# A change to a kernel

A Trainium2 kernel in raw Bass. Each change is traced through the code before it is run; then its result is given, and at the end why.

## The inputs

From the reference program:

~~~python
D_MODEL = 1024
BATCH = 1
SEQ = 512
DEPTH = 1
DEC_BATCH = 8
DEC_SEQ = 1
PAST_LEN = 4096
PAGE_SIZE = 128
N_META = 16
RWKV_WIDTH = D_MODEL // 2
RWKV_HEAD_DIM = 64
RWKV_HEADS = RWKV_WIDTH // RWKV_HEAD_DIM
DECAY_LORA = 64
AAA_LORA = 64
GATE_LORA = 128
SHIFT_WIDTH = 3 * RWKV_WIDTH + DECAY_LORA + AAA_LORA + GATE_LORA
LNX_EPS = 64e-5
RET_WIDTH = D_MODEL // 2
RET_HEADS = 4
RET_KEY_DIM = RET_WIDTH // RET_HEADS
RET_VAL_DIM = RET_WIDTH // RET_HEADS
RET_CHUNK = 128
ROPE_BASE = 10000.0
IN_WIDTH = SHIFT_WIDTH + 4 * RET_WIDTH + 2 * D_MODEL
N_GROUPS = 4
EXPERTS_PER_GROUP = 4
N_EXPERTS = N_GROUPS * EXPERTS_PER_GROUP
TOP_K = 2
EXPERT_FF = 256
RMS_EPS = 1e-6
kernel_name = "rwkv7_retention_hier_moe_step"
F32 = jnp.float32
_drawn_inputs = setup_inputs
def setup_inputs(seed: int = 0) -> dict:
    key = jax.random.key(seed)
    ks = jax.random.split(key, 40)
    n = lambda i, shape, s: jax.random.normal(ks[i], shape, F32) * s
    L = DEPTH
    return {
        'x_prompt': n(0, (BATCH, SEQ, D_MODEL), 1.0),
        'x_sample': n(1, (DEC_BATCH, DEC_SEQ, D_MODEL), 1.0),
        'state_wkv': n(2, (L, DEC_BATCH, RWKV_HEADS, RWKV_HEAD_DIM, RWKV_HEAD_DIM), 1.0),
        'state_shift': n(3, (L, DEC_BATCH, SHIFT_WIDTH), 1.0),
        'state_ret': n(4, (L, DEC_BATCH, RET_HEADS, RET_KEY_DIM, RET_VAL_DIM), 0.5),
        'meta_tokens': n(5, (N_META, D_MODEL), 1.0),
        'norm1_g': 1.0 + n(6, (L, D_MODEL), 0.05),
        'w_in': n(7, (L, D_MODEL, IN_WIDTH), D_MODEL ** -0.5),
        'shift_mu': jax.random.uniform(ks[8], (L, SHIFT_WIDTH), F32),
        'decay_w0': jax.random.uniform(ks[9], (L, RWKV_WIDTH), F32, -6.0, 1.0),
        'decay_up': n(10, (L, DECAY_LORA, RWKV_WIDTH), 0.1),
        'aaa_a0': n(11, (L, RWKV_WIDTH), 0.1),
        'aaa_up': n(12, (L, AAA_LORA, RWKV_WIDTH), 0.5 * AAA_LORA ** -0.5),
        'gate_up': n(13, (L, GATE_LORA, RWKV_WIDTH), GATE_LORA ** -0.5),
        'k_k': 0.85 + n(14, (L, RWKV_WIDTH), 0.05),
        'k_a': 1.0 + n(15, (L, RWKV_WIDTH), 0.05),
        'r_k': n(16, (L, RWKV_HEADS, RWKV_HEAD_DIM), 0.1),
        'lnx_w': 1.0 + n(17, (L, RWKV_WIDTH), 0.05),
        'lnx_b': n(18, (L, RWKV_WIDTH), 0.01),
        'w_branch_a': n(19, (L, RWKV_WIDTH, D_MODEL), RWKV_WIDTH ** -0.5),
        'w_branch_b': n(20, (L, RET_WIDTH, D_MODEL), RET_WIDTH ** -0.5),
        'w_out': n(21, (L, D_MODEL, D_MODEL), D_MODEL ** -0.5),
        'norm2_g': 1.0 + n(22, (L, D_MODEL), 0.05),
        'router_group_w': n(23, (L, D_MODEL, N_GROUPS), D_MODEL ** -0.5),
        'router_group_b': n(24, (L, N_GROUPS), 0.01),
        'router_expert_w': n(25, (L, D_MODEL, N_EXPERTS), D_MODEL ** -0.5),
        'router_expert_b': n(26, (L, N_EXPERTS), 0.01),
        'expert_w_gate': n(27, (L, N_EXPERTS, D_MODEL, EXPERT_FF), D_MODEL ** -0.5),
        'expert_w_up': n(28, (L, N_EXPERTS, D_MODEL, EXPERT_FF), D_MODEL ** -0.5),
        'expert_w_down': n(29, (L, N_EXPERTS, EXPERT_FF, D_MODEL), EXPERT_FF ** -0.5),
        'final_norm_g': 1.0 + n(30, (D_MODEL,), 0.05),
    }
def setup_inputs(seed=0):
    import zlib
    import numpy as np
    out = dict(_drawn_inputs(seed))
    spreads = {}
    factors = {'lnx_b': 5.41, 'router_group_b': 7.312, 'router_expert_b': 8.0}
    for name, (base, spread) in spreads.items():
        noise = np.random.default_rng([zlib.crc32(name.encode()), seed]).standard_normal(out[name].shape)
        drawn = base * np.exp(spread * noise) if base else spread * noise
        out[name] = jnp.asarray(drawn.astype(out[name].dtype))
    for name, factor in factors.items():
        out[name] = (out[name] * factor).astype(out[name].dtype)
    return out
~~~

## The kernel

This version passes the check below. Parts that the changes do not touch are left out, as marked.

~~~python
import math
from contextlib import ExitStack
import numpy as np
import concourse.bass as bass
from concourse import mybir
F32 = mybir.dt.float32
I32 = mybir.dt.int32
BF16 = mybir.dt.bfloat16
ALU = mybir.AluOpType
ACT = mybir.ActivationFunctionType
AX = mybir.AxisListType
P = 128
D = 1024
KD = D // P
META, SEQ, NB = 16, 512, 8
TP = META + SEQ
T = TP + NB
HT = T // 2
PAST = 4096
NP = 4
RH = 4
C = 64
CHUNKS = [(c * C, min(C, TP - c * C)) for c in range((TP + C - 1) // C)]
LEVELS = [1, 2, 4, 8, 16, 32]
DECAY = math.exp(-0.5)
EPS = 1e-6
LNX_EPS = 64e-5
NE, NG, EPG, FF = 16, 4, 4, 256
SLOTS = P
TT = (T + P - 1) // P
LASTT = T - (TT - 1) * P
ROUNDS = (T + SLOTS - 1) // SLOTS
ROWS = NE * SLOTS
SHIFT_TILES = 14
RET0, GA0, GB0 = 14, 30, 38
VEC = {}
# ... lines 37 to 41 left out
NVEC = _n
CON = {}
# ... lines 44 to 50 left out
NCON = _n
NKEEP = CON["perm"][0]
def constants():
    t = np.zeros((P, NCON), np.float32)
    def put(name, a):
        o, w = CON[name]
        a = np.asarray(a, np.float32).reshape(a.shape[0], -1)
        t[:a.shape[0], o:o + w] = a
# ... lines 59 to 80 left out
    def half(b, r, c):
        return (r // (2 * b) == c // (2 * b)) & (r // b % 2 == 1) & (c // b % 2 == 0)
# ... lines 83 to 92 left out
GAMMA = [float(1.0 - 2.0 ** (-5.0 - h)) for h in range(RH)]
RB = []
for _h in range(RH):
    for _r in range(2):
        _js = [j for j in range(TT) if j * P < (_r + 1) * (TP // 2)]
        for _j in _js:
            _i0 = max(_r * (TP // 2), _j * P)
            RB.append((_h, _r, _j, _i0, (_r + 1) * (TP // 2), _j == _js[0], _j == _js[-1]))
def order():
    s = [("j_norm", 0, 0), ("j_norm", 0, 1)]
    def proj(m):
        return [("j_proj", m, 0), ("j_proj", m, 1)]
    for j in range(12):
        s += proj(RET0 + j)
        if 1 <= j <= 8:
            s += [("j_rope", j - 1, 0), ("j_rope", j - 1, 1)]
    s += [("j_vt", t) for t in range(TT)] + [("j_kt", t) for t in range(TT)]
    for h in range(RH):
        s += [("rs_v", h), ("j_proj", RET0 + 12 + h, 0), ("rs_a", h), ("j_proj", RET0 + 12 + h, 1), ("rs_b", h)]
    s += [("j_ros", h) for h in range(RH)] + [("j_rst", h) for h in range(RH)]
# ... lines 113 to 117 left out
    for n, m in enumerate([12, 13, 4, 5, 6, 7, 0, 1, 2, 3, 8, 9, 10, 11]):
# ... lines 119 to 131 left out
        if 8 <= n <= 11:
            s += [("bon_in", n - 8)]
    fill = []
    for m in range(8):
        for st in proj(GB0 + m):
            fill += [("pre", st), st]
        fill += [("j_bb", m, 0), ("j_bb", m, 1)]
    for m in range(8):
        for st in proj(GA0 + m):
            fill += [("pre", st), st]
    def take(n=1):
        out, fill[:] = fill[:n], fill[n:]
        return out
    def whole():
        return take() if fill and fill[0][0] != "pre" and fill[0][0] == "j_proj" else []
    for p in range(NP):
        s += [("j_bon", p, 0), ("j_bon", p, 1)]
    small = []
    for p in range(NP):
        small += [("sm_in", p), ("j_sk", p), ("j_sv", p), ("sm_y", p), ("j_sy", p)]
    mean0 = [("j_mean", p, 0) for p in range(NP)]
    var0 = [("j_var", p, 0) for p in range(NP)]
    s += [("wk_prep", 0)] + take(6)
    for c, (_, w) in enumerate(CHUNKS):
        s += [("wk_a", c)] + take(2)
        if c + 1 < len(CHUNKS):
            s += [("wk_prep", c + 1)]
        for b in LEVELS[1:]:
            if b < w:
                s += [("wk_x", c, b)] + take(1) + [("wk_t", c, b)] + take(1)
        s += whole()
        if c >= 1:
            for _ in range(3):
                if small:
                    s.append(small.pop(0))
        if c == 6:
            s += mean0
        if c == 7:
            s += var0
        s += [("wk_r", c)] + take(1) + [("wk_sa", c)] + take(1) + [("wk_s", c)]
    s += whole() + small
    ba = [("j_ba", m, 0) for m in range(8)]
    for p in range(NP):
        s += [("j_mean", p, 1)] + take(3) + whole()
    s += fill[:]
    fill[:] = []
    s += ba[0:4] + [("j_var", p, 1) for p in range(NP)] + ba[4:]
    s += [("j_ba", m, 1) for m in range(8)]
    s += [("j_out", m, 0) for m in range(8)] + [("j_out", m, 1) for m in range(8)]
    return s
STEPS = order()
JOBS = {s: n for n, s in enumerate([s for s in STEPS if s[0].startswith("j_")])}
KINDS = {"j_proj": "in", "j_bb": "bb", "j_ba": "ba", "j_out": "out"}
WTILES = []
# ... lines 186 to 188 left out
    elif _s[0] in ("j_ba", "j_out"):
        WTILES.append((_s[0], _s[1], (_s[2],)))
WIDX = {(k, m, h): n for n, (k, m, hs) in enumerate(WTILES) for h in hs}
NW = 3
def bank_of(step):
    return JOBS[step] % 2
def hybrid_step(nc, I, O):
    with ExitStack() as ctx:
        E = ctx.enter_context
        sem_names = set()
        def sem(name):
            assert name not in sem_names
            sem_names.add(name)
            return E(nc.semaphore(name))
        NARENA = 52300
        arena = E(nc.sbuf_tensor("arena", [P, NARENA], F32))
# ... lines 205 to 225 left out
        ret_o = at(RH * T, RH, T)
# ... lines 227 to 243 left out
        v_f = at(NP * T, NP, T)
# ... lines 245 to 255 left out
        ep = at(2 * NP * (C + 1), 2, NP, C + 1)
        en = at(NP * C, NP, C)
        ar = at(2 * NP * 2 * C, 2, NP, 2, C)
        bk = at(2 * 2 * NP * C, 2, 2, NP, C)
        bkp = at(2 * NP * C, 2, NP, C)
        tp = at(2 * NP * C, 2, NP, C)
        ab = at(NP * 2 * C, NP, 2, C)
        kq = at(NP * 2 * C, NP, 2, C)
# ... lines 264 to 267 left out
        st = at(2 * NP * C, 2, NP, C)
# ... lines 269 to 280 left out
        shd = at(SHIFT_TILES * NB, SHIFT_TILES, NB)
        def cc(name, *dims, rows=P):
            o, w = CON[name]
            a = con[0:rows, o:o + w] if o < NKEEP else con1[0:rows, o - NKEEP:o - NKEEP + w]
            if len(dims) == 2:
                return a.rearrange("p (a b) -> p a b", a=dims[0])
            if len(dims) == 3:
                return a.rearrange("p (a b c) -> p a b c", a=dims[0], b=dims[1])
            return a
        def vv(name, i):
            o = VEC[name] + i
            return vec[:, o:o + 1]
        ident, bones, ones, perm = cc("ident"), cc("bones"), cc("ones"), cc("perm")
        psum = E(nc.psum_tensor("psum", [P, 4096], F32))
        def bank(b, n=512, rows=P):
            return psum[0:rows, 512 * b:512 * b + n]
# ... lines 297 to 318 left out
        s_on = sem("s_on")
# ... lines 320 to 333 left out
        s_abp = sem("s_abp")
        s_pab = sem("s_pab")
        s_tri = sem("s_tri")
        s_toks = sem("s_toks")
        s_px = sem("s_px")
# ... lines 339 to 363 left out
        def job(step):
            return JOBS[step]
        def job_done(eng, step):
            eng.wait_ge(s_job, JOBS[step] + 1)
        def job_read(eng, step):
            n = JOBS[step]
            eng.wait_ge(s_free[n % 2], n // 2 + 1)
        def job_ps(step, n=HT, rows=P):
            return bank(JOBS[step] % 2, n, rows)
        def cols(hf):
            return slice(hf * HT, (hf + 1) * HT)
        NCH = len(CHUNKS)
        NLEV = [sum(1 for b in LEVELS[1:] if b < w) for _, w in CHUNKS]
        LEV0 = [sum(NLEV[:c]) for c in range(NCH)]
        def wk(c, s):
            t0, w = CHUNKS[c]
            return t0, w, slice(64 * s, 64 * s + 64), slice(64 * s, 64 * s + w)
        def bc(a, n):
            return a.unsqueeze(len(a.shape)).broadcast_to(list(a.shape) + [n])
        def pairs(a):
            return a.unsqueeze(1).broadcast_to([a.shape[0], NP] + list(a.shape[1:]))
        mixer = nc.Block()
        block = mixer.__enter__()
        @block.sync
        def _(sp):
# ... lines 389 to 392 left out
            def tables():
                for dst, src in ((con1, I["con"][:, NKEEP:NCON]), (shs, I["sh0"]), (up_wa, I["up_wa"]),
                                 (up_g, I["up_g"])):
                    sp.dma_start(dst, src).then_inc(s_load2, 16)
            def weights(i):
                kind, m, _ = WTILES[i]
                if i >= NW:
                    k0, m0, h0 = WTILES[i - NW]
                    job_done(sp, (k0, m0, h0[-1]))
                nk = KD if kind in ("j_proj", "j_out") else NP
                sp.dma_start(wt[:, i % NW, 0:nk, :], I["w_" + KINDS[kind]][m]).then_inc(s_w[i % NW], 16)
            for i in range(len(WTILES)):
                if i == 1:
# ... lines 406 to 408 left out
                if i == 16 + NW:
                    sp.wait_ge(s_sn, RH)
                    sp.wait_ge(s_roq, RH)
                    sp.dma_start(O["rets"], s_new).then_inc(s_out, 16)
                    for h in range(RH):
# ... lines 414 to 418 left out
                if i == WIDX[("j_ba", NW, 0)]:
                    for q in range(2):
                        job_done(sp, ("j_proj", GA0 + 7, q))
                    sp.dma_start(u, I["x"]).then_inc(s_xr, 16)
                    sp.wait_ge(s_st, NCH + 1)
                    sp.dma_start(O["wkvp"], st[:, NCH % 2]).then_inc(s_out, 16)
                    sp.wait_ge(s_raw, SHIFT_TILES)
                    sp.dma_start(O["shift"], sh).then_inc(s_out, 16)
# ... lines 427 to 431 left out
        def _(pe):
            mm = nc.tensor.matmul
            def open_job(step):
                n = JOBS[step]
                if n >= 2:
                    pe.wait_ge(s_free[n % 2], n // 2)
                return job_ps(step)
            def products(step, nk, rhs, part=None):
                kind, m, hf = step
                ps = job_ps(step) if part == 1 else open_job(step)
                i = WIDX[step]
                if hf == WTILES[i][2][0] and part != 1:
                    pe.wait_ge(s_w[i % NW], 16 * (i // NW + 1))
                for k in range(nk) if part is None else range(part * nk // 2, (part + 1) * nk // 2):
                    if step == ("j_proj", RET0, 0):
                        pe.wait_ge(s_u, k + 1)
                    if step == ("j_proj", RET0, 1) and k == 0:
                        pe.wait_ge(s_u, 2 * KD)
                    last = mm(ps, wt[:, i % NW, k, :], rhs[:, k, cols(hf)], start=(k == 0), stop=(k == nk - 1))
                if part != 0:
                    last.then_inc(s_job, 1)
            pe.wait_ge(s_load, 32)
            halved = [s_[1] for s_ in STEPS if s_[0] == "pre"]
            for step in STEPS:
                kind = step[0]
                if kind == "j_norm":
                    ps = open_job(step)
                    for k in range(KD):
                        if step[2] == 0:
                            pe.wait_ge(s_sq, k + 1)
                        last = mm(ps, ones, merged[:, k, cols(step[2])], start=(k == 0), stop=(k == KD - 1))
                    last.then_inc(s_job, 1)
                elif kind == "j_proj":
                    products(step, KD, u, 1 if step in halved else None)
                elif kind == "pre":
                    products(step[1], KD, u, 0)
                elif kind == "j_rope":
                    _, j, hf = step
                    if j == 0:
                        pe.wait_ge(s_load2, 64)
                    job_read(pe, ("j_proj", RET0 + j, hf))
                    ps = open_job(step)
                    mm(ps, perm, ret[:, j, cols(hf)], start=True, stop=True).then_inc(s_job, 1)
                elif kind in ("j_vt", "j_kt"):
                    t = step[1]
# ... lines 477 to 539 left out
                elif kind == "j_orms":
                    ps = open_job(step)
                    pe.wait_ge(s_osq, step[1] + 1)
                    mm(ps, ones, tmp[:, step[1], cols(step[2])], start=True, stop=True).then_inc(s_job, 1)
                elif kind == "j_lora":
                    _, k, p, hf = step
# ... lines 546 to 548 left out
                    w, x = (up_g, gd) if k == "g" else (up_wa, wad)
                    mm(ps, w[rows, p * P:(p + 1) * P], x[rows, cols(hf)], start=True, stop=True)\
                        .then_inc(s_job, 1)
                elif kind in ("j_kkn", "j_bon"):
                    _, p, hf = step
                    ps = open_job(step)
                    pe.wait_ge(s_kkt if kind == "j_kkn" else s_bont, p + 1)
                    mm(ps, bones, tmp[:, p, cols(hf)],
                       start=True, stop=True).then_inc(s_job, 1)
                elif kind == "j_bb":
                    if step[1:] == (0, 0):
                        pe.wait_ge(s_on, RH)
                    products(step, NP, ret_o)
                elif kind == "wk_a":
                    c = step[1]
                    t0, w, _, _ = wk(c, 0)
                    q = c % 2
                    pe.wait_ge(s_ab, c + 1)
                    if c:
                        pe.wait_ge(s_tri, 3 * c)
                        pe.wait_ge(s_tt, LEV0[c])
                        pe.wait_ge(s_rr, c)
                        pe.wait_ge(s_sa, c)
                        pe.wait_ge(s_st, c + 1)
                        pe.wait_ge(s_y, c)
                        pe.wait_ge(s_toks, 3 * c)
                    for s in range(2):
                        _, _, full, part = wk(c, s)
                        for p in range(NP):
                            rhs = ar[full, q, p, :, 0:w]
                            o = psum[part, 1024 + 128 * p:1024 + 128 * p + 128]\
                                .rearrange("p (a b) -> p a b", a=2)[:, :, 0:w]
                            mm(o, bk[full, q, 0, p, 0:w], rhs, start=True, stop=True)
                            o = psum[part, 1536 + 128 * p:1536 + 128 * p + 128]\
                                .rearrange("p (a b) -> p a b", a=2)[:, :, 0:w]
                            mm(o, bk[full, q, 1, p, 0:w], rhs, start=True, stop=True)
                            last = mm(psum[part, 2048 + 64 * p:2048 + 64 * p + w], ar[full, q, p, 0, 0:w],
                                      bk[full, q, 0, p, 0:w], start=True, stop=True)
                    last.then_inc(s_pab, 1)
                    for i in range(3):
                        b = 7 - i
                        if i == 1:
                            pe.wait_ge(s_abp, c + 1)
                        for p in range(NP):
                            src = v_f[:, p, t0:t0 + w] if i == 0 else bkp[:, i - 1, p, 0:w]
                            last = nc.tensor.transpose(bank(b, 512, w)[:, p * P:(p + 1) * P], src, ident)
                        last.then_inc(s_px, 1)
                elif kind == "wk_x":
                    _, c, b = step
                    l = LEVELS.index(b)
                    if b == 2:
                        pe.wait_ge(s_tri, 3 * c + 3)
                    else:
                        pe.wait_ge(s_tt, LEV0[c] + l - 1)
                    for s in range(2):
                        _, w, full, part = wk(c, s)
                        for p in range(NP):
                            last = mm(psum[part, 2048 + 64 * p:2048 + 64 * p + w], ab[part, p, 0, 0:w],
                                      tp[part, 0, p, 0:w], start=True, stop=True)
                    last.then_inc(s_pt, 1)
                elif kind == "wk_t":
                    _, c, b = step
                    l = LEVELS.index(b)
                    pe.wait_ge(s_xl, LEV0[c] + l)
                    if b == 2:
                        pe.wait_ge(s_toks, 3 * c + 3)
                    for s in range(2):
                        _, w, full, part = wk(c, s)
                        for p in range(NP):
                            if 2 * b < w:
# ... lines 619 to 623 left out
                elif kind == "wk_r":
                    c = step[1]
                    q = c % 2
                    pe.wait_ge(s_st, c + 1)
                    pe.wait_ge(s_toks, 3 * c + 3)
                    for s in range(2):
                        _, w, full, part = wk(c, s)
                        for p in range(NP):
                            o = psum[part, 3072 + 64 * p:3072 + 64 * p + 64]
                            mm(o, ar[full, q, p, 0, 0:w], st[full, q, p, :], start=True, stop=False)
                            last = mm(o, kq[part, p, 0, 0:w], tok[part, 0, p, :], start=False, stop=True)
                    last.then_inc(s_psa, 1)
                elif kind == "wk_sa":
# ... lines 637 to 670 left out
                elif kind in ("j_mean", "j_var"):
                    _, p, hf = step
                    ps = open_job(step)
                    if kind == "j_mean":
                        pe.wait_ge(s_y, 1 + (HT - 1) // C if hf == 0 else NCH)
                        if hf:
                            pe.wait_ge(s_ys, NP)
# ... lines 678 to 689 left out
        SHIFT_ORDER = [s_[1] for s_ in STEPS if s_[0] == "j_proj" and s_[1] < SHIFT_TILES and s_[2] == 0]
        def shifted(m):
            return [r_f, k_f, v_f][m // 4][:, m % 4, :] if m < 12 else (wad, gd)[m - 12]
        @block.scalar
        def _(act):
            own = [0]
            def run(ins, s=None):
                if s is None:
                    own[0] += 1
                    ins.then_inc(s_act, 1)
                    act.wait_ge(s_act, own[0])
                else:
                    ins.then_inc(s, 1)
            def f(out, in_, fn=ACT.Copy, s=None, **kw):
                run(nc.scalar.activation(out, in_, fn, **kw), s)
            act.wait_ge(s_load, 32)
            for step in STEPS:
# ... lines 707 to 771 left out
                elif kind == "wk_prep":
# ... lines 773 to 779 left out
                    if c >= 2:
                        act.wait_ge(s_st, c)
                    f(ep[:, c % 2, :, 1:w + 1], ly[:, :, t0:t0 + w], ACT.Exp, scale=-DECAY, s=s_e)
                    f(en[:, :, 0:w], ly[:, :, t0:t0 + w], ACT.Exp, scale=DECAY, s=s_e)
                elif kind == "wk_a":
                    c = step[1]
                    if c:
                        act.wait_ge(s_ps, 2 * c)
                    for i in range(3):
                        act.wait_ge(s_px, 3 * c + i + 1)
                        for s in range(2):
                            _, w, full, part = wk(c, s)
                            src = bank(7 - i, 512, w).rearrange("t (p s k) -> t p s k", p=NP, s=2)[:, :, s, :]
                            nc.scalar.activation(tok[part, i, :, :], src, ACT.Copy).then_inc(s_toks if s else s_act, 1)
                            if s == 0:
                                own[0] += 1
# ... lines 796 to 816 left out
        def _(dve):
# ... lines 818 to 820 left out
            def run(ins, s=None):
                s = s_dve if s is None else s
                counts[s.name] = counts.get(s.name, 0) + 1
                ins.then_inc(s, 1)
                if s.name in alone:
                    dve.wait_ge(s, counts[s.name])
            alone = {x.name for x in (s_dve, s_sq, s_u, s_shift, s_kq, s_vb, s_sn, s_od, s_osq, s_ph, s_kkt,
                                      s_bont, s_ab, s_abp, s_tri, s_tt, s_st, s_smt, s_ws, s_on, s_xl, s_ys, s_vsd, s_ya,
                                      s_mg, s_x2)}
            def tt(out, a, b, op=ALU.mult, s=None):
                run(v.tensor_tensor(out, a, b, op), s)
            def stt(out, a, sc_, b, op0, op1, s=None):
                run(v.scalar_tensor_tensor(out, a, sc_, b, op0, op1), s)
            def ts(out, a, s1, s2, op0, op1=None, s=None):
                run(v.tensor_scalar(out, a, s1, s2, op0, op1) if op1 is not None
                    else v.tensor_scalar(out, a, s1, None, op0), s)
            dve.wait_ge(s_load, 32)
            run(v.memset(eps, EPS))
            run(v.memset(lnx_eps, LNX_EPS))
            for k in range(KD):
# ... lines 841 to 843 left out
            for step in STEPS:
# ... lines 845 to 925 left out
                elif kind == "phase2":
                    dve.wait_ge(s_out, 32)
                    dve.wait_ge(s_att, len(RB))
                    run(v.memset(raw[:, :, 0:1], 0.0), s_ph)
                elif kind == "j_orms" and step[2]:
# ... lines 931 to 961 left out
                elif kind == "wk_prep":
# ... lines 963 to 965 left out
                    if c == 0:
                        run(v.memset(ep[:, :, :, 0:1], 1.0))
                        run(v.memset(st[:, 0], 0.0), s_st)
                    dve.wait_ge(s_e, 2 * c + 2)
                    if c >= 2:
                        dve.wait_ge(s_ps, 2 * c - 2)
                    x = slice(t0, t0 + w)
                    tt(bk[:, q, 0, :, 0:w], b_f[:, :, x], en[:, :, 0:w])
                    tt(bk[:, q, 1, :, 0:w], k_f[:, :, x], en[:, :, 0:w])
                    stt(ar[:, q, :, 0, 0:w], kk_f[:, :, x], -1.0, ep[:, q, :, 0:w], ALU.mult, ALU.mult)
                    tt(ar[:, q, :, 1, 0:w], r_f[:, :, x], ep[:, q, :, 1:w + 1], s=s_ab)
                    if c:
                        dve.wait_ge(s_px, 3 * c)
                    for i in range(2):
                        tt(bkp[:, i, :, 0:w], bk[:, q, i, :, 0:w], bc(ep[:, q, :, w], w), s=s_abp if i else None)
                elif kind == "wk_a":
                    c = step[1]
                    t0, w, _, _ = wk(c, 0)
                    dve.wait_ge(s_pab, c + 1)
                    if c:
                        dve.wait_ge(s_ps, 2 * c)
                    b2 = bank(2).rearrange("t (p a k) -> t p a k", p=NP, a=2)
                    b3 = bank(3).rearrange("t (p a k) -> t p a k", p=NP, a=2)
                    ai = pairs(cc("ai", 2, C)[:, :, 0:w])
                    tt(tp[:, 1, :, 0:w], b2[:, :, 0, 0:w], pairs(cc("lev0t")[:, 0:w]))
                    tt(tp[:, 0, :, 0:w], bank(4, 256).rearrange("t (p k) -> t p k", p=NP)[:, :, 0:w],
                       pairs(cc("lev", 6, C)[:, 0, 0:w]))
                    for i in range(2):
                        tt(tp[:, i, :, 0:w], tp[:, i, :, 0:w], pairs(cc("eye")[:, 0:w]), ALU.add, s=s_tri if i else None)
                    tt(ab[:, :, :, 0:w], b2[:, :, :, 0:w], ai, s=s_tri)
                    tt(kq[:, :, :, 0:w], b3[:, :, :, 0:w], ai, s=s_tri)
                elif kind == "wk_x":
                    _, c, b = step
                    l = LEVELS.index(b)
                    _, w, _, _ = wk(c, 0)
                    dve.wait_ge(s_pt, LEV0[c] + l)
                    tt(xl[:, :, 0:w], bank(4, 256).rearrange("t (p k) -> t p k", p=NP)[:, :, 0:w],
                       pairs(cc("lev", 6, C)[:, l, 0:w]), s=s_xl)
                elif kind == "wk_t":
                    _, c, b = step
                    l = LEVELS.index(b)
                    _, w, _, _ = wk(c, 0)
                    dve.wait_ge(s_pr, LEV0[c] + l)
                    f0 = 0 if 2 * b < w else 1
                    ps = bank(5).rearrange("t (a p k) -> t a p k", a=2, p=NP)
                    tt(tp[:, f0:2, :, 0:w], ps[:, f0:2, :, 0:w], tp[:, f0:2, :, 0:w], ALU.add, s=s_tt)
                elif kind == "wk_s":
                    c = step[1]
# ... lines 1014 to 1025 left out
                    def tok_bc(a):
                        return bc(a[:, p, TP:T], 64)
# ... lines 1028 to 1085 left out
        NWE = 4
# ... lines 1087 to 1104 left out
        NS = TT * (1 + NG)
# ... lines 1106 to 1123 left out
        zero = E(nc.sbuf_tensor("zero", [P, ROUNDS * NE], I32))
# ... lines 1125 to 1127 left out
        oneb = E(nc.sbuf_tensor("oneb", [P, P], BF16))
        trib = E(nc.sbuf_tensor("trib", [P, P], BF16))
        selb = E(nc.sbuf_tensor("selb", [P, TT, NE], BF16))
        token = E(nc.sbuf_tensor("token", [P, TT], I32))
        d_i = E(nc.sbuf_tensor("d_i", [P, 2, TT], I32))
        c_w = E(nc.sbuf_tensor("c_w", [P, 2, TT], F32))
        d_f = E(nc.sbuf_tensor("d_f", [P, 2, TT], F32))
        in_r = E(nc.sbuf_tensor("in_r", [P, 2, TT], F32))
        cw_r = E(nc.sbuf_tensor("cw_r", [P, 2, TT], F32))
        dcl = E(nc.sbuf_tensor("dcl", [P, 2, TT], F32))
        n_rounds = E(nc.sbuf_tensor("n_rounds", [P, 1], I32))
        ids = E(nc.sbuf_tensor("ids", [P, NE], I32))
        eps2 = E(nc.sbuf_tensor("eps2", [P, 1], F32))
        u2_dram = nc.dram_tensor("u2_rows", [T, D], F32, kind="Internal").ap()
        id_dram = nc.dram_tensor("id_list", [ROUNDS * ROWS, 1], I32, kind="Internal").ap()
        y_dram = nc.dram_tensor("y_rows", [ROWS, D], F32, kind="Internal").ap()
# ... lines 1144 to 1169 left out
        def rows_of(t):
            return LASTT if t == TT - 1 else P
        def load_expert(eng, e):
            eng.dma_start(we[:, e % NWE, 0:4096], I["w_gu"][e]).then_inc(s_we[e % NWE], 16)
            eng.dma_start(we[:, e % NWE, 4096:6144], I["w_dn"][e]).then_inc(s_we[e % NWE], 16)
        with nc.Block() as block:
            @block.sync
            def _(sp):
                for dst, src in ((wr, I["w_r"]), (bias, I["b_r"]), (g_row[:, 0, :], I["g2row"]),
                                 (g_row[:, 1, :], I["gfrow"])):
                    sp.dma_start(dst, src).then_inc(d_ld, 16)
                sp.wait_ge(d_z, 1)
                sp.dma_start(id_dram.rearrange("(p c) o -> p (c o)", p=P), zero[:, :]).then_inc(d_zw, 16)
# ... lines 1183 to 1191 left out
            def _(pool):
                nc.gpsimd.memset(zero[:, :], 0).then_inc(d_z, 1)
                nc.gpsimd.iota(token[:, :], [[P, TT]], base=0, channel_multiplier=1).then_inc(d_tok, 1)
                pool.wait_ge(d_tok, 1)
                pool.wait_ge(d_zw, 16)
                pool.wait_ge(d_ids, 1)
                for i in range(2):
                    for t in range(TT):
                        n = rows_of(t)
                        pool.indirect_dma_start(id_dram, bass.IndirectOffsetOnAxis(ap=d_i[0:n, i, t:t + 1], axis=0),
                                                token[0:n, t:t + 1], None).then_inc(d_sc, 16)
                pool.wait_ge(d_sc, 16 * 2 * TT)
# ... lines 1204 to 1257 left out
                def run(ins, s=None):
                    if s is None:
                        own[0] += 1
                        ins.then_inc(d_dve, 1)
                        dve.wait_ge(d_dve, own[0])
                    else:
                        ins.then_inc(s, 1)
                        dve.wait_ge(s, 1)
                def tt(out, x, y, op=ALU.mult, s=None):
                    run(v.tensor_tensor(out, x, y, op), s)
# ... lines 1268 to 1352 left out
            def at_least(eng, s, per, n):
                assert n > 0
                eng.wait_ge(s, r * per + n)
            with nc.Block() as block:
                @block.sync
                def _(sp):
                    sp.dma_start(ids[:, :], id_rows[bass.ds(r * P, P), :]).then_inc(q_id, 16)
                    for e in range(NWE, NE):
                        at_least(sp, q_dn, NE, e - NWE + 1)
                        load_expert(sp, e)
                    at_least(sp, q_dn, NE, NE)
                    sp.nop(nofuse=True)
                    with sp.If(r + 1 < rounds):
                        for e in range(NWE):
                            load_expert(sp, e)
                @block.gpsimd
                def _(pool):
                    def then(s, per, n):
                        at_least(pool, s, per, n)
                        pool.nop(nofuse=True)
# ... lines 1373 to 1393 left out
                    def to_channels(e):
                        at_least(pe, q_g[e % 2], 8 * 16, 16 * (e // 2 + 1))
                        if e:
                            at_least(pe, q_ue, NE, e)
                        for k in range(KD):
                            last = nc.tensor.transpose(psum[:, P * k:P * (k + 1)], ug[:, e % 2, P * k:P * (k + 1)], ident)
                        last.then_inc(q_tr, 1)
# ... lines 1401 to 1434 left out
                    def rows_in(e):
                        at_least(act, q_tr, NE, e + 1)
                        a(ue[:, e % 2].rearrange("p k t -> p (k t)"), psum[:, 0:1024], ACT.Copy).then_inc(q_ue, 1)
# ... lines 1438 to 1456 left out
                    def tt(out, x, y, op, s):
                        v.tensor_tensor(out, x, y, op).then_inc(s, 1)
# ... lines 1459 to 1501 left out
        fs = E(nc.sbuf_tensor("fs", [P, 2 * TT], F32))
        with nc.Block() as block:
            @block.scalar
            def _(act):
                for t in range(TT):
                    n = rows_of(t)
                    nc.scalar.activation(ug[0:n, 0, :], x2t[0:n, t, :], ACT.Square, accum_out=fs[0:n, t:t + 1])\
                        .then_inc(z_ss, 1)
                    act.wait_ge(z_ss, t + 1)
                    nc.scalar.activation(fs[0:n, TT + t:TT + t + 1], fs[0:n, t:t + 1], ACT.Sqrt, scale=1.0 / D,
                                         bias=eps2[0:n, :]).then_inc(z_rt, 1)
            @block.vector
            def _(dve):
                v = nc.vector
                for t in range(TT):
                    n = rows_of(t)
                    dve.wait_ge(z_rt, t + 1)
                    v.reciprocal(fs[0:n, TT + t:TT + t + 1], fs[0:n, TT + t:TT + t + 1]).then_inc(z_rc, 1)
                    dve.wait_ge(z_rc, t + 1)
                    v.scalar_tensor_tensor(x2t[0:n, t, :], x2t[0:n, t, :], fs[0:n, TT + t:TT + t + 1], g_row[0:n, 1, :],
                                           ALU.mult, ALU.mult).then_inc(z_y, 1)
            @block.sync
            def _(sp):
                for t in range(TT):
                    n = rows_of(t)
                    sp.wait_ge(z_y, t + 1)
                    sp.dma_start(O["y"][t * P:t * P + n, :], x2t[0:n, t, :]).then_inc(z_out, 16)
                sp.wait_ge(z_out, 16 * TT)
# ... lines 1530 to 1540 left out
    def tiles(w):
        return c(w.reshape(w.shape[0] // P, P, w.shape[1] // P, P).transpose(2, 1, 0, 3))
# ... lines 1543 to 1556 left out
def host_outputs(o):
    r = {}
    r["wkvp"] = o["wkvp"].reshape(2, 64, 4, 64).transpose(2, 0, 3, 1).reshape(1, 1, 8, 64, 64)
    r["wkvs"] = o["wkvs"].reshape(2, 64, 4, 8, 64).transpose(3, 2, 0, 4, 1).reshape(1, 8, 8, 64, 64)
    sh = o["shift"].transpose(2, 1, 0).reshape(9, 14 * P)
    r["shiftp"], r["shifts"] = sh[0].reshape(1, 1, -1), sh[1:].reshape(1, 8, -1)
    r["retp"] = o["retp"].transpose(1, 0, 2)[None, None]
    r["rets"] = o["rets"].transpose(2, 1, 0, 3)[None]
    return r
OUTS = {"y": (T, D), "wkvp": (P, NP, 64), "shift": (P, SHIFT_TILES, 9), "retp": (P, RH, P),
        "wkvs": (P, NP, NB, 64), "rets": (P, RH, NB, P)}
def kernel(**inputs):
    import concourse.bacc as bacc
    from concourse.bass_utils import run_bass_kernel_spmd
    nc = bacc.Bacc("TRN2", target_bir_lowering=False, num_devices=1)
    arrays = host_inputs({n: np.asarray(a) for n, a in inputs.items()})
    ins = {n: nc.dram_tensor(f"in_{n}", a.shape, F32, kind="ExternalInput").ap() for n, a in arrays.items()}
    outs = {n: nc.dram_tensor(f"out_{n}", s, F32, kind="ExternalOutput").ap() for n, s in OUTS.items()}
    hybrid_step(nc, ins, outs)
    r = run_bass_kernel_spmd(nc, [{f"in_{n}": a for n, a in arrays.items()}], core_ids=[0]).results[0]
    o = host_outputs({n: r[f"out_{n}"] for n in OUTS})
    y = r["out_y"]
    return (y[None, META:TP], y[TP:T, None], o["wkvp"], o["shiftp"], o["retp"], o["wkvs"], o["shifts"], o["rets"])
~~~

## The check

Each version is built for the chip and then run in the instruction-level simulator with its race detector on. The run must end, and the outputs must be finite and agree with the reference within bounds. A version can fail by a data race, a semaphore race, a deadlock, NaN or inf, wrong values, a read of memory that it has not written, or a refusal by the build. The simulator fills memory that was never written with NaN and refuses most reads of bytes that still belong to an earlier tile.

## Change 1, to the kernel above

~~~diff
--- before.py
+++ after.py
@@ -98,6 +98,7 @@
         for _j in _js:
             _i0 = max(_r * (TP // 2), _j * P)
             RB.append((_h, _r, _j, _i0, (_r + 1) * (TP // 2), _j == _js[0], _j == _js[-1]))
+PARTS = {"j_proj": 4, "j_bb": 2}
 def order():
     s = [("j_norm", 0, 0), ("j_norm", 0, 1)]
     def proj(m):
@@ -132,48 +133,61 @@
         if 8 <= n <= 11:
             s += [("bon_in", n - 8)]
     fill = []
+    def parts(st, n):
+        return [("pre", st, i) for i in range(n - 1)] + [st]
     for m in range(8):
         for st in proj(GB0 + m):
-            fill += [("pre", st), st]
-        fill += [("j_bb", m, 0), ("j_bb", m, 1)]
+            fill += parts(st, PARTS["j_proj"])
+        for hf in range(2):
+            fill += parts(("j_bb", m, hf), PARTS["j_bb"])
     for m in range(8):
         for st in proj(GA0 + m):
-            fill += [("pre", st), st]
+            fill += parts(st, PARTS["j_proj"])
+    small = []
+    budget = [0]
     def take(n=1):
-        out, fill[:] = fill[:n], fill[n:]
+        out = []
+        for _ in range(n):
+            if fill:
+                out.append(fill.pop(0))
+            if small and budget[0] and (not fill or fill[0][0] == "pre" and fill[0][2] == 0):
+                out.append(small.pop(0))
+                budget[0] -= 1
         return out
     def whole():
-        return take() if fill and fill[0][0] != "pre" and fill[0][0] == "j_proj" else []
+        out = []
+        while fill and not (fill[0][0] == "pre" and fill[0][2] == 0):
+            out += take()
+        return out
     for p in range(NP):
         s += [("j_bon", p, 0), ("j_bon", p, 1)]
-    small = []
     for p in range(NP):
         small += [("sm_in", p), ("j_sk", p), ("j_sv", p), ("sm_y", p), ("j_sy", p)]
-    mean0 = [("j_mean", p, 0) for p in range(NP)]
-    var0 = [("j_var", p, 0) for p in range(NP)]
-    s += [("wk_prep", 0)] + take(6)
+    s += [("wk_prep", 0)] + take(8)
     for c, (_, w) in enumerate(CHUNKS):
-        s += [("wk_a", c)] + take(2)
+        budget[0] = 4 if c else 0
+        if c == 6:
+            small += [("j_mean", p, 0) for p in range(NP)]
+        if c == 7:
+            small += [("j_var", p, 0) for p in range(NP)]
+        s += [("wk_a", c)] + take(3)
         if c + 1 < len(CHUNKS):
             s += [("wk_prep", c + 1)]
         for b in LEVELS[1:]:
             if b < w:
                 s += [("wk_x", c, b)] + take(1) + [("wk_t", c, b)] + take(1)
-        s += whole()
-        if c >= 1:
-            for _ in range(3):
-                if small:
-                    s.append(small.pop(0))
-        if c == 6:
-            s += mean0
-        if c == 7:
-            s += var0
+                if b == 2:
+                    s += [("wk_k", c)]
         s += [("wk_r", c)] + take(1) + [("wk_sa", c)] + take(1) + [("wk_s", c)]
-    s += whole() + small
+        s += take(1)
+    s += whole()
+    budget[0] = len(small)
+    s += small
+    small[:] = []
     ba = [("j_ba", m, 0) for m in range(8)]
     for p in range(NP):
-        s += [("j_mean", p, 1)] + take(3) + whole()
-    s += fill[:]
+        s += [("j_mean", p, 1)] + take(PARTS["j_proj"])
+    s += fill
     fill[:] = []
     s += ba[0:4] + [("j_var", p, 1) for p in range(NP)] + ba[4:]
     s += [("j_ba", m, 1) for m in range(8)]
@@ -438,17 +452,18 @@
                 return job_ps(step)
             def products(step, nk, rhs, part=None):
                 kind, m, hf = step
-                ps = job_ps(step) if part == 1 else open_job(step)
+                np_ = PARTS.get(kind)
+                ps = job_ps(step) if part else open_job(step)
                 i = WIDX[step]
-                if hf == WTILES[i][2][0] and part != 1:
+                if hf == WTILES[i][2][0] and not part:
                     pe.wait_ge(s_w[i % NW], 16 * (i // NW + 1))
-                for k in range(nk) if part is None else range(part * nk // 2, (part + 1) * nk // 2):
+                for k in range(nk) if part is None else range(part * nk // np_, (part + 1) * nk // np_):
                     if step == ("j_proj", RET0, 0):
                         pe.wait_ge(s_u, k + 1)
                     if step == ("j_proj", RET0, 1) and k == 0:
                         pe.wait_ge(s_u, 2 * KD)
                     last = mm(ps, wt[:, i % NW, k, :], rhs[:, k, cols(hf)], start=(k == 0), stop=(k == nk - 1))
-                if part != 0:
+                if part is None or part == np_ - 1:
                     last.then_inc(s_job, 1)
             pe.wait_ge(s_load, 32)
             halved = [s_[1] for s_ in STEPS if s_[0] == "pre"]
@@ -462,9 +477,12 @@
                         last = mm(ps, ones, merged[:, k, cols(step[2])], start=(k == 0), stop=(k == KD - 1))
                     last.then_inc(s_job, 1)
                 elif kind == "j_proj":
-                    products(step, KD, u, 1 if step in halved else None)
+                    products(step, KD, u, PARTS[kind] - 1 if step in halved else None)
                 elif kind == "pre":
-                    products(step[1], KD, u, 0)
+                    if step[1] == ("j_bb", 0, 0):
+                        pe.wait_ge(s_on, RH)
+                    _, whole_step, part = step
+                    products(whole_step, *((KD, u) if whole_step[0] == "j_proj" else (NP, ret_o)), part)
                 elif kind == "j_rope":
                     _, j, hf = step
                     if j == 0:
@@ -556,9 +574,7 @@
                     mm(ps, bones, tmp[:, p, cols(hf)],
                        start=True, stop=True).then_inc(s_job, 1)
                 elif kind == "j_bb":
-                    if step[1:] == (0, 0):
-                        pe.wait_ge(s_on, RH)
-                    products(step, NP, ret_o)
+                    products(step, NP, ret_o, PARTS[kind] - 1)
                 elif kind == "wk_a":
                     c = step[1]
                     t0, w, _, _ = wk(c, 0)
@@ -585,19 +601,26 @@
                             last = mm(psum[part, 2048 + 64 * p:2048 + 64 * p + w], ar[full, q, p, 0, 0:w],
                                       bk[full, q, 0, p, 0:w], start=True, stop=True)
                     last.then_inc(s_pab, 1)
-                    for i in range(3):
+                    for i in range(2):
                         b = 7 - i
                         if i == 1:
                             pe.wait_ge(s_abp, c + 1)
                         for p in range(NP):
-                            src = v_f[:, p, t0:t0 + w] if i == 0 else bkp[:, i - 1, p, 0:w]
+                            src = v_f[:, p, t0:t0 + w] if i == 0 else bkp[:, 0, p, 0:w]
                             last = nc.tensor.transpose(bank(b, 512, w)[:, p * P:(p + 1) * P], src, ident)
                         last.then_inc(s_px, 1)
+                elif kind == "wk_k":
+                    c = step[1]
+                    _, w, _, _ = wk(c, 0)
+                    pe.wait_ge(s_toks, 3 * c + 1)
+                    for p in range(NP):
+                        last = nc.tensor.transpose(bank(7, 512, w)[:, p * P:(p + 1) * P], bkp[:, 1, p, 0:w], ident)
+                    last.then_inc(s_px, 1)
                 elif kind == "wk_x":
                     _, c, b = step
                     l = LEVELS.index(b)
                     if b == 2:
-                        pe.wait_ge(s_tri, 3 * c + 3)
+                        pe.wait_ge(s_tri, 3 * c + 2)
                     else:
                         pe.wait_ge(s_tt, LEV0[c] + l - 1)
                     for s in range(2):
@@ -610,8 +633,6 @@
                     _, c, b = step
                     l = LEVELS.index(b)
                     pe.wait_ge(s_xl, LEV0[c] + l)
-                    if b == 2:
-                        pe.wait_ge(s_toks, 3 * c + 3)
                     for s in range(2):
                         _, w, full, part = wk(c, s)
                         for p in range(NP):
@@ -626,6 +647,7 @@
                     q = c % 2
                     pe.wait_ge(s_st, c + 1)
                     pe.wait_ge(s_toks, 3 * c + 3)
+                    pe.wait_ge(s_tri, 3 * c + 3)
                     for s in range(2):
                         _, w, full, part = wk(c, s)
                         for p in range(NP):
@@ -781,15 +803,16 @@
                         act.wait_ge(s_st, c)
                     f(ep[:, c % 2, :, 1:w + 1], ly[:, :, t0:t0 + w], ACT.Exp, scale=-DECAY, s=s_e)
                     f(en[:, :, 0:w], ly[:, :, t0:t0 + w], ACT.Exp, scale=DECAY, s=s_e)
-                elif kind == "wk_a":
+                elif kind in ("wk_a", "wk_k"):
                     c = step[1]
-                    if c:
+                    if c and kind == "wk_a":
                         act.wait_ge(s_ps, 2 * c)
-                    for i in range(3):
+                    for i in (0, 1) if kind == "wk_a" else (2,):
                         act.wait_ge(s_px, 3 * c + i + 1)
                         for s in range(2):
                             _, w, full, part = wk(c, s)
-                            src = bank(7 - i, 512, w).rearrange("t (p s k) -> t p s k", p=NP, s=2)[:, :, s, :]
+                            src = bank(6 if i == 1 else 7, 512, w)\
+                                .rearrange("t (p s k) -> t p s k", p=NP, s=2)[:, :, s, :]
                             nc.scalar.activation(tok[part, i, :, :], src, ACT.Copy).then_inc(s_toks if s else s_act, 1)
                             if s == 0:
                                 own[0] += 1
@@ -985,7 +1008,6 @@
                     if c:
                         dve.wait_ge(s_ps, 2 * c)
                     b2 = bank(2).rearrange("t (p a k) -> t p a k", p=NP, a=2)
-                    b3 = bank(3).rearrange("t (p a k) -> t p a k", p=NP, a=2)
                     ai = pairs(cc("ai", 2, C)[:, :, 0:w])
                     tt(tp[:, 1, :, 0:w], b2[:, :, 0, 0:w], pairs(cc("lev0t")[:, 0:w]))
                     tt(tp[:, 0, :, 0:w], bank(4, 256).rearrange("t (p k) -> t p k", p=NP)[:, :, 0:w],
@@ -993,7 +1015,6 @@
                     for i in range(2):
                         tt(tp[:, i, :, 0:w], tp[:, i, :, 0:w], pairs(cc("eye")[:, 0:w]), ALU.add, s=s_tri if i else None)
                     tt(ab[:, :, :, 0:w], b2[:, :, :, 0:w], ai, s=s_tri)
-                    tt(kq[:, :, :, 0:w], b3[:, :, :, 0:w], ai, s=s_tri)
                 elif kind == "wk_x":
                     _, c, b = step
                     l = LEVELS.index(b)
@@ -1001,6 +1022,9 @@
                     dve.wait_ge(s_pt, LEV0[c] + l)
                     tt(xl[:, :, 0:w], bank(4, 256).rearrange("t (p k) -> t p k", p=NP)[:, :, 0:w],
                        pairs(cc("lev", 6, C)[:, l, 0:w]), s=s_xl)
+                    if b == 2:
+                        tt(kq[:, :, :, 0:w], bank(3).rearrange("t (p a k) -> t p a k", p=NP, a=2)[:, :, :, 0:w],
+                           pairs(cc("ai", 2, C)[:, :, 0:w]), s=s_tri)
                 elif kind == "wk_t":
                     _, c, b = step
                     l = LEVELS.index(b)
~~~

### Trace

1. The hunks, in order.
   - `PARTS` is new: j_proj is cut into 4 parts and j_bb into 2.
   - `order()`: `fill` is built of parts. `take` also hands out `small` steps against a budget, and `whole` now loops. `wk_k` is placed after the b == 2 level, and `take` counts change.
   - `products`: `part` runs over `np_` parts, and `s_job` rises on the last part.
   - PE `pre`/`j_bb`: the `s_on` wait moves to the first part.
   - PE `wk_a`: two transposes instead of three (banks 7 and 6). The third moves to `wk_k` on bank 7, behind `s_toks >= 3c + 1`.
   - PE `wk_x` b == 2 waits `s_tri >= 3c + 2`. `wk_t` drops its `s_toks` wait. `wk_r` gains `s_tri >= 3c + 3`.
   - ACT: the `tok` copies are split between `wk_a` (i = 0, 1) and `wk_k` (i = 2, bank 7).
   - DVE: the `kq` product moves from `wk_a` to `wk_x` b == 2. The `wk_prep` branch has no hunk.

2. `fill` arithmetic. A j_proj gives three ("pre", st, i) and then st. For j_proj `nk` is 8, so parts cover k 0–1, 2–3, 4–5 and 6–7, with start at k = 0 and stop at k = 7. For j_bb `nk` is 4, so the parts are 0–1 and 2–3. `last.then_inc(s_job, 1)` fires only at part 3 or part 1, once per job. Does an extra `open_job` come from a later part? `ps = job_ps(step) if part else open_job(step)` opens only for part None or 0. Closed.

3. Can a `small` job fall between the parts of an open job and upset the alternating banks 0 and 1? `take` emits a small step only when `not fill or fill[0][0] == "pre" and fill[0][2] == 0`, that is, when the next fill step starts a fresh job. JOBS numbers are taken at the final part, and no other job lies between its parts there. At the tail, `whole()` aligns `fill` first. The list holds 8·12 + 8·8 = 160 steps. Takes are 8 before the loop, 16 in each of eight full chunks (3 + 10 + 3), and 12 in the last chunk of width 16 (3 + 6 + 3), giving 148. The 12 left are three projections, so `take(4)` in the j_mean loop stays aligned. Closed.

4. The `s_on` wait now sits at ("pre", ("j_bb", 0, 0), 0), ahead of the first read of `ret_o`. Later j_bb steps follow on the same engine. Closed.

5. `s_tri` per chunk: the `eye` add with i = 1 gives 3c + 1, `ab` gives 3c + 2, and `kq` in `wk_x` b == 2 gives 3c + 3. PE `wk_x` reads `ab` and `tp[:, 0]`, both done by 3c + 2. `wk_r` reads `kq` and waits 3c + 3. The next `wk_a` waits `s_tri, 3 * c`, the whole previous chunk, before rewriting bank 3. The counts agree. Every level loop holds b == 2, since even w = 16 exceeds 2.

6. `s_toks` and bank 7. For chunk 0, ACT copies i = 0 out of bank 7 and raises `s_toks` to 1 at s = 1. ScalarE is strict FIFO, and the s = 1 copy follows the s = 0 copy there, but the Trainium skill warns against taking plain queue order as data visibility in the Vector engine's case. Here PE needs only that both reads of bank 7 have ended before it writes. The ordering rests on in-order ACT copies of the same bank, as in the earlier arrangement of `s_toks`. `wk_k` waits `s_toks >= 3c + 1`, and ACT waits `s_px >= 3c + 3` before copying i = 2. No obvious collision.

7. `s_px` consumers now. PE raises it twice in `wk_a(c)`, to 3c + 2, and once in `wk_k(c)`, to 3c + 3. Who waits for the third? The unchanged DVE `wk_prep` branch:
   `if c: dve.wait_ge(s_px, 3 * c)`, ahead of the `bkp` products.
   For `wk_prep` of chunk 1 this is `s_px >= 3`, since `bkp` is one buffer read by the transposes of chunk 0. Before the change all three increments came from `wk_a(0)`, which precedes `wk_prep(1)`.

8. Where does `wk_k(0)` stand relative to `wk_prep(1)`? The loop for c = 0 emits: `wk_a 0`, take(3), `wk_prep 1`, `wk_x 0 2`, take, `wk_t 0 2`, take, `wk_k 0`. Each engine walks STEPS in this order.
   - PE: `wk_a(0)` ends with `s_px` = 2. The `wk_x(0, 2)` wait `s_tri >= 2` is met by DVE's `wk_a(0)`, and PE issues its matmuls. Then `wk_t(0, 2)` does `pe.wait_ge(s_xl, LEV0[c] + l)` with LEV0[0] = 0 and l = LEVELS.index(2) = 1, so `s_xl >= 1`.
   - DVE: after `wk_a(0)` it enters `wk_prep(1)`, writes `bk` and `ar`, and stops at `s_px >= 3`. Its `wk_x(0, 2)` step, where `tt(xl, ..., s=s_xl)` gives the first `s_xl`, lies after that.
   - PE reaches `wk_k(0)`, the only source of the third `s_px`, after `wk_t(0, 2)`.

9. Could another increment break the ring? `s_px` is raised at the two printed transpose sites only, and `s_xl` by the `wk_x` product on DVE. ACT copying i = 0 and 1 raises `s_toks` to 2 and then waits `s_px >= 3` itself in its own `wk_k`; it does not feed either semaphore. Its `wk_prep(1)` comes earlier in the list and needs no `wk_k`. The fill jobs raise `s_job` and `s_free` only. The PE wait is in program order on its queue: the reorder window the Trainium skill describes for TensorE pulls weight loads forward, and does not move `wk_k` past a wait. The left-out lines 963–965 open the branch and 619–623 hold matmuls after the `s_xl` wait; neither removes the two printed waits.

10. Anything that fails sooner? Through `wk_a(0)` the changed code runs with budget 0, chunk 0's `c` waits are skipped, and the operands are the old ones with unchanged shapes. `wk_k` transposes `bkp[:, 1]` into PSUM bank 7 as the earlier loop did into bank 5; no new buffer is allocated. WTILES and WIDX are built from the j_ steps, partly in left-out lines, and the order of jobs stays gapless.

11. Weighing: the cycle DVE (`s_px >= 3`) → PE `wk_k(0)` → PE `wk_t(0, 2)` (`s_xl >= 1`) → DVE `wk_x(0, 2)` holds on every schedule at the first chunk. It is met before any later hazard could matter. The forecast is that PE, DVE and then ACT stand waiting in chunk 0 and the run never ends.

Verdict before the run: it deadlocks (chance of passing: 3 in 100).

### Result

The version deadlocked.

~~~text
DeadlockException: Deadlock detected!
simulate(): machine quiescent with 44 timeline(s) still parked — deadlock:
  core 0 I-1396: parked on SemWait { wait: SyncWait { sync_type: semaphore, id: 149, ant_name: Some("s_xl"), wait_mode: sem_ge_imm, wait_value: Some(1), wait_reg: None }, receive_overhead_ns: 29 }
  core 0 I-141: parked on SemWait { wait: SyncWait { sync_type: semaphore, id: 109, ant_name: Some("s_job"), wait_mode: sem_ge_imm, wait_value: Some(182), wait_reg: None }, receive_overhead_ns: 0 }
  core 0 I-4486: parked on SemWait { wait: SyncWait { sync_type: semaphore, id: 148, ant_name: Some("s_px"), wait_mode: sem_ge_imm, wait_value: Some(3), wait_reg: None }, receive_overhead_ns: 8 }
[cut]
~~~

## Trying a fix

Step 8 already found the ring: I-1396's `s_xl` 1 is the PE wait; I-4486's `s_px` 3 is ACT's wait in `wk_k(0)`, the one of step 9; I-141's `s_job` 182 follows. The message is cut. A repair must issue `wk_k` before the next `wk_prep`; moving `wk_prep` keeps the deferral and bank 7.

~~~diff
--- before.py
+++ after.py
@@ -172,6 +172,4 @@
             small += [("j_var", p, 0) for p in range(NP)]
         s += [("wk_a", c)] + take(3)
-        if c + 1 < len(CHUNKS):
-            s += [("wk_prep", c + 1)]
         for b in LEVELS[1:]:
             if b < w:
@@ -179,4 +177,6 @@
                 if b == 2:
                     s += [("wk_k", c)]
+                    if c + 1 < len(CHUNKS):
+                        s += [("wk_prep", c + 1)]
         s += [("wk_r", c)] + take(1) + [("wk_sa", c)] + take(1) + [("wk_s", c)]
         s += take(1)
~~~

DVE now issues `wk_x` and `wk_t` of b == 2 before waiting for `s_px` at 3c + 3, so PE reaches `wk_k`, and `bkp` keeps its guard. `wk_prep` still precedes the next `wk_a`, and every chunk has b == 2. The risks are a left-out wait tied to the old place of `wk_prep`, and a race in the new `small` order or in the split `s_toks` counts. Both look less likely than a pass. Chance of passing: 82 in 100.

The patched version passed the check.

The run passes, so the ring is gone and no left-out wait needed the old place of `wk_prep`; it was not run on a chip. The patch cures the fault. "A repair must issue `wk_k` before the next `wk_prep`" is too strong: in the printed lines only the `bkp` product with i = 1 overwrites what `wk_k` reads, so only it and its wait for the third `s_px` need the later place. The product with i = 0 needs only the second `s_px` of the chunk before, which `wk_a` still raises. Moving the i = 1 product and its wait alone, which was not run, would keep what this gives up, the early `Exp`, `bk` and `ar` work during the b == 2 level. The message names no engine, and I-4486 is ACT's `wk_k(0)`, which also waits for `s_px` at 3, so the DVE wait is read from the code and not from the message.

## Why change 1 failed

The deciding rule is program order per engine, from the code: a wait holds back everything queued behind it on that engine, and neither PE nor DVE can pass its own wait. Before the change all three transposes sat in `wk_a(c)`, ahead of `wk_prep(c + 1)`, which protected the unedited wait. A chip would hang too (not run): the Trainium skill's "Debugging Trainium Hangs" names unsatisfiable semaphore waits as a cause.

The trace in hindsight. The forecast was right. Steps 7 and 8 decided it: the unchanged wait for the third `s_px`, then the ring. The recount of step 3 holds: 160 fill steps, 148 taken, 12 left.

Step 9 rested in part on left-out lines; the deadlock, and the pass once only the place of `wk_prep` was changed, bear it out. Step 6 closed softly, on "No obvious collision"; the patched version, which keeps that bank 7 arrangement, passed the check, and a chip was not run. Whether DVE stood at `s_px >= 3` as well as ACT cannot be read from the message, which is cut and names no engine. The parked `s_xl` wait of `wk_t(0, 2)` shows that the DVE product of `wk_x(0, 2)` had not been done, as the ring requires.

To carry over. When a semaphore increment is moved to a later step, find every wait whose count includes it, the unedited ones too, and check on each engine's program order that no such wait sits ahead of work the moved increment itself depends on.
